# A change to a kernel

A Trainium2 kernel in raw Bass. Each change is traced through the code before it is run; then its result is given, and at the end why.

## The inputs

From the reference program:

~~~python
D_MODEL = 1024
BATCH = 1
SEQ = 1024
DEPTH = 2
GRID_W = 64
CTX_LEN = 256
HEAD_DIM = 64
GROUP_HEADS = 4
GROUP_WIDTH = GROUP_HEADS * HEAD_DIM
N_MIXERS = 4
MIX_WIDTH = N_MIXERS * GROUP_WIDTH
KV_HEADS = 2
KV_GROUPS = GROUP_HEADS // KV_HEADS
KV_WIDTH = KV_HEADS * HEAD_DIM
GDN_CONV = 3
GDN_CHUNK = 64
HGRN_CHUNK = 16
Q_BLOCK = 128
WINDOW = 128
ROPE_THETA = 10000.0
D_FF = 2816
FFN_CONV = 3
N_MOD = 6
EPS = 1e-6
NEG = -1e30
F32 = jnp.float32
IN_SIZES = (
    3 * GROUP_WIDTH,
    GROUP_WIDTH,
    2 * GROUP_HEADS,
    2 * GROUP_HEADS,
    GROUP_WIDTH,
    2 * KV_WIDTH,
    GROUP_WIDTH,
    2 * KV_WIDTH,
    GROUP_WIDTH,
    2 * GROUP_WIDTH,
    GROUP_WIDTH,
    GROUP_WIDTH,
)
IN_WIDTH = sum(IN_SIZES)
kernel_name = 'hybrid_parallel_heads_dit_block'
_drawn_inputs = setup_inputs
def setup_inputs(seed: int = 0) -> dict:
    key = jax.random.key(seed)
    ks = jax.random.split(key, 25)
    def normal(k, shape, scale):
        return jax.random.normal(k, shape, F32) * scale
    def gain(k, shape):
        return 1.0 + 0.05 * jax.random.normal(k, shape, F32)
    dt = jnp.exp(jax.random.uniform(ks[14], (DEPTH, 2, GROUP_HEADS), F32, math.log(1e-3), math.log(1e-1)))
    return {
        'x': normal(ks[0], (BATCH, SEQ, D_MODEL), 1.0),
        'c': normal(ks[1], (BATCH, D_MODEL), 1.0),
        'ctx': normal(ks[2], (BATCH, CTX_LEN, D_MODEL), 1.0),
        'c_ctx': normal(ks[3], (D_MODEL,), 1.0),
        'ada_w': normal(ks[4], (DEPTH, D_MODEL, N_MOD * D_MODEL), D_MODEL ** -0.5),
        'ada_b': normal(ks[5], (DEPTH, N_MOD * D_MODEL), 0.02),
        'norm_pre_mix': gain(ks[6], (DEPTH, D_MODEL)),
        'norm_post_mix': gain(ks[7], (DEPTH, D_MODEL)),
        'norm_pre_ffn': gain(ks[8], (DEPTH, D_MODEL)),
        'norm_post_ffn': gain(ks[9], (DEPTH, D_MODEL)),
        'w_in': normal(ks[10], (DEPTH, D_MODEL, IN_WIDTH), D_MODEL ** -0.5),
        'w_out': normal(ks[11], (DEPTH, MIX_WIDTH, D_MODEL), MIX_WIDTH ** -0.5),
        'gdn_conv_w': normal(ks[12], (DEPTH, GDN_CONV, 3 * GROUP_WIDTH), GDN_CONV ** -0.5),
        'gdn_a_log': jnp.log(jax.random.uniform(ks[13], (DEPTH, 2, GROUP_HEADS), F32, 1.0, 16.0)),
        'gdn_dt_bias': dt + jnp.log(-jnp.expm1(-dt)),
        'gdn_norm': gain(ks[15], (DEPTH, HEAD_DIM)),
        'attn_q_norm': gain(ks[16], (DEPTH, HEAD_DIM)),
        'attn_k_norm': gain(ks[17], (DEPTH, HEAD_DIM)),
        'swa_sink': normal(ks[18], (DEPTH, GROUP_HEADS), 0.5),
        'hgrn_lb_raw': normal(ks[19], (DEPTH, 2, GROUP_WIDTH), 0.5),
        'hgrn_norm': gain(ks[20], (DEPTH, HEAD_DIM)),
        'ffn_w_up': normal(ks[21], (DEPTH, D_MODEL, 2 * D_FF), D_MODEL ** -0.5),
        'ffn_conv_w': normal(ks[22], (DEPTH, FFN_CONV, 2 * D_FF), FFN_CONV ** -0.5),
        'ffn_conv_b': normal(ks[23], (DEPTH, 2 * D_FF), 0.02),
        'ffn_w_down': normal(ks[24], (DEPTH, D_FF, D_MODEL), D_FF ** -0.5),
    }
def setup_inputs(seed=0):
    import zlib
    import numpy as np
    out = dict(_drawn_inputs(seed))
    spreads = {}
    factors = {'gdn_norm': 2.953,
     'attn_q_norm': 8.0,
     'attn_k_norm': 8.0,
     'swa_sink': 59.076,
     'hgrn_lb_raw': 7.213,
     'hgrn_norm': 2.904,
     'ffn_conv_b': 4.096}
    for name, (base, spread) in spreads.items():
        noise = np.random.default_rng([zlib.crc32(name.encode()), seed]).standard_normal(out[name].shape)
        drawn = base * np.exp(spread * noise) if base else spread * noise
        out[name] = jnp.asarray(drawn.astype(out[name].dtype))
    for name, factor in factors.items():
        out[name] = (out[name] * factor).astype(out[name].dtype)
    return out
~~~

## The kernel

This version passes the check below. Parts that the changes do not touch are left out, as marked.

~~~python
from contextlib import ExitStack
import numpy as np
import concourse.bass as bass
from concourse import mybir
ALU = mybir.AluOpType
ACT = mybir.ActivationFunctionType
F32 = mybir.dt.float32
F32R = mybir.dt.float32r
U32 = mybir.dt.uint32
BF16 = mybir.dt.bfloat16
AX_X = mybir.AxisListType.X
P = 128
D_MODEL = 1024
SEQ = 1024
CTX = 256
T = SEQ + CTX
# ... lines 17 to 19 left out
KD = D_MODEL // P
# ... lines 21 to 23 left out
FG = 2
# ... lines 25 to 68 left out
C_SIN = C_COS + SEQ
NC = C_SIN + SEQ
# ... lines 71 to 73 left out
def constants():
# ... lines 75 to 96 left out
    pos = np.arange(SEQ)
# ... lines 98 to 100 left out
    c[:, C_COS:C_COS + SEQ] = np.cos(ang.astype(np.float64))[:, pair].T
    c[:, C_SIN:C_SIN + SEQ] = np.sin(ang.astype(np.float64))[:, pair].T * np.where(i % 2, 1, -1)[:, None]
    return c
class Chip:
# ... lines 105 to 115 left out
    def twin(self, stack, name, shape):
        whole = self.sb(stack, name, shape)
        offset = self.nc.sbuf_base - 4 * int(np.prod(shape[1:]))
# ... lines 119 to 125 left out
    def mark(self, name):
        if name not in self.lent:
            if len(self.lent) == len(self.marks):
                self.marks.append(Mark(self.sem(self.whole, f"mark{len(self.marks)}")))
            self.lent[name] = self.marks[len(self.lent)]
        return self.lent[name]
# ... lines 132 to 143 left out
        self.sem, self.base = sem, 0
    def at(self, n):
        return self.base + n
# ... lines 147 to 207 left out
def combine_gain(dve, k, layer, m, own):
    part = k.all_mods[:, (layer * N_MOD + m) * KD:(layer * N_MOD + m + 1) * KD, :]
# ... lines 210 to 214 left out
    dve.tensor_tensor(part, part, widen(k.all_vecs[:, layer, col:col + KD], 2), ALU.mult).then_inc(own, 1)
    dve.wait_ge(own, 1)
    dve.sem_inc(own, -1)
def token_parts(n):
    return [(0, SEQ, 0)] + ([(SEQ, n, 1)] if n > SEQ else [])
# ... lines 220 to 361 left out
        for lo, w in SEGS:
# ... lines 363 to 394 left out
def input_projection_phase(k, a, layer):
    with k.phase() as st:
        w_hi = k.sb(st, "w_hi", [P, 2, KD, P], F32R)
        raw, w_lo = k.twin(st, "w_raw", [P, 2, KD, P])
        assert layer == 0 or k.nc.sbuf_base == k.factor_at
# ... lines 400 to 408 left out
        n_own = SEQ if layer == DEPTH - 1 else T
        whole_pairs = T_GQ // 2
        item, start = ITEM[layer], ITEM_START[layer]
# ... lines 412 to 416 left out
        norm = Norm(k, st, T, 0, 1, sq, acc, k.factor if layer else out[:, 0, :], ps[1], ada=a["ada_first"] if layer == 0 else None)
        if layer == 0:
# ... lines 419 to 426 left out
        def load(sp, s, tile):
            sp.wait_ge(w_free[s], 1)
            sp.sem_inc(w_free[s], -1)
            sp.dma_start(raw[:, s], a["w_in"][layer, tile]).then_inc(w_in[s], 16)
        def load_item(act, s, tile):
            act.wait_ge(ada_free[s], 1)
            act.sem_inc(ada_free[s], -1)
            act.dma_start(ada_w[:, s], a[f"ada_rest{layer}"][tile]).then_inc(ada_in[s], 16)
# ... lines 435 to 503 left out
        with k.nc.Block() as block:
            @block.sync
            def _(sp):
# ... lines 507 to 509 left out
                if layer == 0:
# ... lines 511 to 520 left out
            def _(pe):
                if layer == 0:
# ... lines 523 to 534 left out
            def _(dve):
# ... lines 536 to 558 left out
                for l, m in ((0, 2), (0, 4), (0, 5), (1, 1)) if layer == 0 else ((1, 2), (1, 4), (1, 5)):
# ... lines 560 to 599 left out
def conv_parts(n):
    return [(0, SEQ)] + ([(SEQ, n)] if n > SEQ else [])
def gate_phase(k, o, oT_tile, z_tile, gain_col, n, ahead=None):
    with k.phase() as st:
# ... lines 604 to 610 left out
        with k.nc.Block() as block:
# ... lines 612 to 629 left out
            def _(pe):
                for s in range(2):
                    pe.wait_ge(sq_done.sem, sq_done.at(s + 1))
                    for lo, w in SEGS[0:2 if n == SEQ else 3]:
# ... lines 634 to 653 left out
def gdn_rows_phase(k, qkv, bg):
    with k.phase() as st:
        sq = k.sb(st, "sq", [P, 4, T])
        ps = [k.banks(st, f"ps{s}", 3) for s in range(2)]
        factors = k.sb(st, "factors", [P, 4, T])
        lin, soft = k.sb(st, "lin", [HD, T]), k.sb(st, "soft", [HD, T])
        r = [factors[:, j, :] for j in range(4)]
# ... lines 661 to 746 left out
def gdn_mixer_phase(k, qkv, bg_rows, out, with_ctx):
    with k.phase() as st:
# ... lines 749 to 759 left out
        last = [bg_rows[:, 2 * P * d:2 * P * (d + 1)].rearrange("q (r a f) -> q r a f", r=2, a=2) for d in range(2)]
# ... lines 761 to 769 left out
        after = k.sb(st, "after", [P, 2, NT, H])
# ... lines 771 to 820 left out
        def wants(c):
            return with_ctx or c < SEQ // P
# ... lines 823 to 1493 left out
def gdn_group(k, a, layer, with_ctx):
# ... lines 1495 to 1500 left out
    def first_out_tile(sp):
        sp.dma_start(k.out_first[:, :, :], a["w_out"][layer, 0]).then_inc(k.out_ahead.sem, 16)
    gate_phase(k, k.oT[:, 0:2, :], 0, T_Z, V_GNORM, T if with_ctx else SEQ, first_out_tile)
def hgrn_mixer_phase(k, o, with_ctx):
    with k.phase() as st:
# ... lines 1506 to 1523 left out
        blocks = NT if with_ctx else SEQ // P
# ... lines 1525 to 1960 left out
def hgrn_group(k, with_ctx, ahead):
    with k.phase() as st:
        o = k.sb(st, "mixed_h", [P, 1, 2, T])
        hgrn_mixer_phase(k, o[:, 0], with_ctx)
        gate_phase(k, o[:, 0], 6, T_HG, V_HNORM, T if with_ctx else SEQ, ahead)
# ... lines 1966 to 1973 left out
class RowsAhead:
    def __init__(self, k, tiles, x, swapped, v):
        self.k, self.tiles, self.x, self.swapped, self.v = k, tiles, x, swapped, v
    def load(self, eng):
        k = self.k
        for j in range(3):
            rows = k.rows[self.tiles[j]]
            eng.dma_start(self.x[j], rows).then_inc(k.x_ahead[j].sem, 16)
            for e in range(2):
                eng.dma_start(self.swapped[j][e:P:2, 0:SEQ], rows[1 - e:P:2, 0:SEQ]).then_inc(k.swapped_ahead[j].sem, 16)
    def load_values(self, eng):
        eng.dma_start(self.v, self.k.rows[self.tiles[3]]).then_inc(self.k.v_ahead.sem, 16)
# ... lines 1986 to 1991 left out
def attention_rows_phase(k, rows, normed, extra, QA, QB, KA, KB, VO):
    with k.phase() as st:
# ... lines 1994 to 2002 left out
        cos, sin = k.table[:, 3 * P:3 * P + SEQ], k.table[:, 3 * P + SEQ:]
# ... lines 2004 to 2008 left out
        with k.nc.Block() as block:
# ... lines 2010 to 2061 left out
            def _(dve):
                def partner(j):
                    dve.wait_ge(k.table_ahead.sem, k.table_ahead.at(16))
                    dve.wait_ge(k.swapped_ahead[j].sem, k.swapped_ahead[j].at(32))
                    if normed:
                        dve.scalar_tensor_tensor(swapped[j][:, 0:SEQ], swapped[j][:, 0:SEQ], k.vec(swapped_gains[j]), sin,
                                                 ALU.mult, ALU.mult).then_inc(sin_done.sem, 1)
                    else:
                        dve.tensor_tensor(swapped[j][:, 0:SEQ], swapped[j][:, 0:SEQ], sin, ALU.mult).then_inc(sin_done.sem, 1)
                def plain(j):
                    dve.wait_ge(k.x_ahead[j].sem, k.x_ahead[j].at(16))
                    dve.tensor_tensor(x[j][:, 0:SEQ], x[j][:, 0:SEQ], cos, ALU.mult).then_inc(cos_done.sem, 1)
                def itself(j):
                    dve.wait_ge(sq_done.sem, sq_done.at(j + 1))
                    dve.scalar_tensor_tensor(x[j][:, 0:SEQ], x[j][:, 0:SEQ], k.vec(gains[j]), cos, ALU.mult, ALU.mult)\
                        .then_inc(cos_done.sem, 1)
                    dve.tensor_scalar(x[j][:, SEQ:T], x[j][:, SEQ:T], k.vec(gains[j]), None, ALU.mult).then_inc(context_done.sem, 1)
                def together(j):
                    dve.wait_ge(sin_done.sem, sin_done.at(j + 1))
                    dve.wait_ge(cos_done.sem, cos_done.at(j + 1))
                    dve.tensor_tensor(x[j][:, 0:SEQ], x[j][:, 0:SEQ], swapped[j][:, 0:SEQ], ALU.add).then_inc(added.sem, 1)
# ... lines 2083 to 2172 left out
def query_blocks(window, with_ctx):
    near_ctx = SEQ // P
    blocks = []
    for b in range(2):
        for h in range(H):
# ... lines 2178 to 2181 left out
            else:
# ... lines 2183 to 2192 left out
                for c in range(4 * b, 4 * b + 4):
                    lo, hi = max(c - 1, 0), min(c + 1, 7)
                    bands = (((512, 1),) if c > 0 else ()) + (((512 + P * (c + 1 - lo), 2),) if c < 7 else ())
                    maxima.append((h, P * c, [(SEQ, CTX, 256), (P * lo, P * (hi + 1 - lo), 512)], bands,
                                   256, 512 + P * (hi + 1 - lo)))
            blocks.append(Queries(h // 2, [h], q0, 512, units, maxima))
    if with_ctx:
        for g in range(2):
            units = [[(near_ctx + j, 2 * g + x, SEQ, CTX, CTX * x, CTX * x, ()) for x in range(2)] for j in range(2)]
            maxima = [(2 * g + x, SEQ + P * i, [(SEQ, CTX, 256)], (), 256, 512) for x in range(2) for i in range(2)]
            blocks.append(Queries(g, [2 * g, 2 * g + 1], SEQ, CTX, units, maxima))
# ... lines 2204 to 2438 left out
def attention_groups(k, a, with_ctx):
    with k.phase() as st:
# ... lines 2441 to 2443 left out
        assert k.nc.sbuf_base == k.table_at
# ... lines 2445 to 2454 left out
class Refresh:
    def __init__(self, k, segs, orders, m_gate, m_shift, m_scale, y, sq1, sq2, acc1, acc2, r1, r2, sums):
        self.k, self.segs, self.orders = k, segs, orders
        self.m_gate, self.m_shift, self.m_scale = m_gate, m_shift, m_scale
        self.y, self.sq1, self.sq2, self.acc1, self.acc2, self.r1, self.r2, self.sums = (
            y, sq1, sq2, acc1, acc2, r1, r2, sums)
        for m in self.names:
            k.mark(m)
    names = ("sq1_done acc1_done sum1_done ln1_done r1_done scaled x_added sq2_done acc2_done sum2_done ln2_done r2_done "
             "h_done hi_done lo_done").split()
    def mark(self, name):
        return self.k.mark(name)
    def mod(self, m, s, t):
        c = 1 if self.segs[s][0] >= SEQ else 0
        return self.k.mods[:, m * KD + t, c:c + 1]
    def cols(self, s):
        lo, w = self.segs[s]
        return slice(lo, lo + w)
    def square1(self, act, s, p, src):
        w = self.segs[s][1]
        sq1_done, acc1_done, sum1_done = (self.mark(m) for m in "sq1_done acc1_done sum1_done".split())
        if p == 0:
            if s >= 2:
                act.wait_ge(sum1_done.sem, sum1_done.at(s - 1))
            into = self.acc1[:, s % 2, 0:w]
# ... lines 2480 to 2484 left out
    def add1(self, dve, s, p):
        w = self.segs[s][1]
        sq1_done, acc1_done = self.mark("sq1_done"), self.mark("acc1_done")
        dve.wait_ge(sq1_done.sem, sq1_done.at(8 * s + p + 1))
        if p:
            acc = self.acc1[:, s % 2, 0:w]
# ... lines 2491 to 2493 left out
    def sum1(self, pe, s):
        w = self.segs[s][1]
# ... lines 2496 to 2499 left out
        pe.matmul(self.sums[0][:, 0:w], self.k.const(C_ONES), self.acc1[:, s % 2, 0:w], start=True, stop=True)\
            .then_inc(sum1_done.sem, 1)
    def ln1(self, act, s):
        w = self.segs[s][1]
        sum1_done, ln1_done, scaled = (self.mark(m) for m in "sum1_done ln1_done scaled".split())
        act.wait_ge(sum1_done.sem, sum1_done.at(s + 1))
        if s:
            act.wait_ge(scaled.sem, scaled.at(8 * s))
        act.activation(self.r1[:, 0:w], self.sums[0][:, 0:w], ACT.Ln, scale=1.0 / D_MODEL, bias=self.k.eps[:, 0:1])\
            .then_inc(ln1_done.sem, 1)
    def exp1(self, act, s):
        w = self.segs[s][1]
        ln1_done, r1_done = self.mark("ln1_done"), self.mark("r1_done")
        act.wait_ge(ln1_done.sem, ln1_done.at(s + 1))
        act.activation(self.r1[:, 0:w], self.r1[:, 0:w], ACT.Exp, scale=-0.5).then_inc(r1_done.sem, 1)
    def scale_y(self, dve, s, p):
        w, t = self.segs[s][1], self.orders[s][p]
        r1_done, scaled = self.mark("r1_done"), self.mark("scaled")
        dve.wait_ge(r1_done.sem, r1_done.at(s + 1))
        y = self.y(s, t)
        dve.scalar_tensor_tensor(y, y, self.mod(self.m_gate, s, t), self.r1[:, 0:w], ALU.mult, ALU.mult)\
            .then_inc(scaled.sem, 1)
    def add_x(self, dve, s, p):
        t = self.orders[s][p]
        scaled, x_added = self.mark("scaled"), self.mark("x_added")
        x = self.k.xT[:, t, self.cols(s)]
        dve.wait_ge(scaled.sem, scaled.at(8 * s + p + 1))
        dve.tensor_tensor(x, x, self.y(s, t), ALU.add).then_inc(x_added.sem, 1)
    def square2(self, act, s, p):
        w, t = self.segs[s][1], self.orders[s][p]
        x_added, sq2_done, acc2_done, sum2_done = (self.mark(m) for m in "x_added sq2_done acc2_done sum2_done".split())
        act.wait_ge(x_added.sem, x_added.at(8 * s + p + 1))
        if p == 0:
            if s:
                act.wait_ge(sum2_done.sem, sum2_done.at(s))
            into = self.acc2[:, 0:w]
        else:
            if s or p >= 3:
                act.wait_ge(acc2_done.sem, acc2_done.at(7 * s + max(p - 2, 0)))
            into = self.sq2[:, p % 2, 0:w]
        act.activation(into, self.k.xT[:, t, self.cols(s)], ACT.Square).then_inc(sq2_done.sem, 1)
    def add2(self, dve, s, p):
        w = self.segs[s][1]
        sq2_done, acc2_done = self.mark("sq2_done"), self.mark("acc2_done")
        dve.wait_ge(sq2_done.sem, sq2_done.at(8 * s + p + 1))
        if p:
            if p > 1:
                dve.wait_ge(acc2_done.sem, acc2_done.at(7 * s + p - 1))
            dve.tensor_tensor(self.acc2[:, 0:w], self.acc2[:, 0:w], self.sq2[:, p % 2, 0:w], ALU.add)\
                .then_inc(acc2_done.sem, 1)
    def sum2(self, pe, s):
        w = self.segs[s][1]
        acc2_done, sum2_done, ln2_done = self.mark("acc2_done"), self.mark("sum2_done"), self.mark("ln2_done")
        pe.wait_ge(acc2_done.sem, acc2_done.at(7 * s + 7))
        if s:
            pe.wait_ge(ln2_done.sem, ln2_done.at(s))
# ... lines 2556 to 2587 stand in the diff
        dve.scalar_tensor_tensor(self.k.h[:, t, self.cols(s)], self.k.xT[:, t, self.cols(s)],
                                 self.mod(self.m_scale, s, t), self.factor2_of(s), ALU.mult, ALU.mult)\
            .then_inc(h_done.sem, 1)
# ... lines 2591 to 2599 stand in the diff
        hi_done, lo_done = self.mark("hi_done"), self.mark("lo_done")
        dve.wait_ge(hi_done.sem, hi_done.at(8 * s + t + 1))
        dve.scalar_tensor_tensor(self.k.lo[:, t, self.cols(s)], self.k.h[:, t, self.cols(s)],
                                 self.mod(self.m_shift, s, t), self.k.hi[:, t, self.cols(s)].bitcast(F32),
                                 ALU.add, ALU.subtract).then_inc(lo_done.sem, 1)
    def close(self):
        n = len(self.segs)
        for name in self.names:
            per = {"acc1_done": 7, "acc2_done": 7, "sum1_done": 1, "ln1_done": 1, "r1_done": 1, "sum2_done": 1,
                   "ln2_done": 1, "r2_done": 1}.get(name, 8)
            self.k.mark(name).base += per * n
def segment_products(pe, place, w, rhs, cols, n_k, wait=None):
    for t in range(n_k):
        if wait is not None:
            wait(t)
        for i, (a, b) in enumerate(((0, 0), (1, 0), (0, 1))):
            mm = pe.matmul(place, w[a][:, t, :], rhs[b][:, t, cols],
                           start=(t == 0 and i == 0), stop=(t == n_k - 1 and i == 2))
# ... lines 2618 to 2631 stand in the diff
        wd_raw, wd_lo = k.twin(st, "wd_raw", [P, FG, D_MODEL])
        g_hi, at_g = k.sb(st, "g_hi", [P, 2, FG, T], F32R), k.nc.sbuf_base
        at_g -= 4 * 2 * FG * T
        g_whole, g_lo = k.twin(st, "g_whole", [P, 2, FG, T])
        y = k.sb(st, "y", [P, 2, T])
        at_y = k.nc.sbuf_base - 4 * 2 * T
        ps = [k.banks(st, f"ps{s}", 3) for s in range(2)]
        spare = k.banks(st, "spare", 2)
        sums = [spare[:, 0:512], spare[:, 512:1024]]
# ... lines 2641 to 2656 stand in the diff
        acc1, acc2 = over("acc1", [P, 2, 512], at_y), over("acc2", [P, 512], at_y + 4096)
        r1, r2 = over("r1", [P, 512], at_y + 6144), over("r2", [P, 512], at_y + 8192)
        by_tile = "p (t m) -> p t m"
        w_raw, w_hi, w_lo = ([u[:, 1]] + [d[:, q, :].rearrange(by_tile, m=P) for q in range(2)] + [m[:, :, :]]
                             for u, d, m in ((wu_raw, wd_raw, more_raw), (wu_hi, wd_hi, w_more), (wu_lo, wd_lo, more_lo)))
        if last % 2:
            w_raw, w_hi, w_lo = w_raw[::-1], w_hi[::-1], w_lo[::-1]
        instances = [(s, p, orders[s][p]) for s in range(last + 1) for p in tiles]
        end = len(instances)
        loads, load_of, held, last_use = [], {}, {}, {}
        for i, (s, p, t) in enumerate(instances):
            if held.get(t % 4) != t:
                loads.append((t, last_use.get(t % 4)))
                held[t % 4] = t
            load_of[i] = max(j for j, (tile, _) in enumerate(loads) if tile == t)
            last_use[t % 4] = i
        fresh = {min(i for i in load_of if load_of[i] == j): j for j in range(len(loads))}
        w_in = [k.mark(f"out_w_in{q}") for q in range(4)]
        w_hi_done, w_lo_done, o_hi_done, o_lo_done, out_done, evicted, spilled = (
            k.mark(m) for m in "w_hi_done w_lo_done o_hi_done o_lo_done out_done evicted spilled".split())
        ref = Refresh(k, segs, orders, 2, 3, 4, mixed,
                      sq1, sq2, acc1, acc2, r1, r2, sums)
        sq1_done, x_added, lo_done = k.mark("sq1_done"), k.mark("x_added"), k.mark("lo_done")
        wu_in, wu_free, wu_pool, wu_pe = (k.sems(st, s, 2) for s in ("wu_in", "wu_free", "wu_pool", "wu_pe"))
# ... lines 2681 to 2693 left out
        last_raw, last_hi, last_lo = (x[:, :, :, :].rearrange(whole) for x in (wu_raw, wu_hi, wu_lo))
        def place_of(i):
            w = segs[instances[i][0]][1]
            at = 512 * (i % 4 // 2)
            return ps[i % 2][:, at:at + w]
        def cols(s):
            lo, w = segs[s]
# ... lines 2701 to 2703 left out
        def load_up(sp, j, u, s):
            sp.wait_ge(wu_free[s], 1)
            sp.sem_inc(wu_free[s], -1)
            sp.dma_start(wu_raw[:, s], a["w_up"][layer, s * KF + j * FG + u]).then_inc(wu_in[s], 16)
        def load_down(sp, j):
            for u in range(FG):
                sp.wait_ge(wd_free[u], 1)
                sp.sem_inc(wd_free[u], -1)
                sp.dma_start(wd_raw[:, u], a["w_down"][layer, j * FG + u]).then_inc(wd_in[u], 16)
        def close_layer(sp):
            for t in tiles:
                sp.dma_start(k.h[:, t, 0:n], k.x_dram[:, t, 0:n]).then_inc(x_back.sem, 16)
            if layer == DEPTH - 1:
                for t in tiles:
                    wait_closed(sp, t)
                    sp.dma_start(a["out"][:, t, :], k.xT[:, t, 0:SEQ]).then_inc(stored.sem, 16)
                sp.wait_ge(stored.sem, stored.at(16 * KD))
        def load_last_down(sp):
            for u in range(FG):
                sp.wait_ge(wu_free[u], 1)
                sp.sem_inc(wu_free[u], -1)
                sp.dma_start(last_raw[:, u], a["w_down"][layer, (N_FG - 1) * FG + u]).then_inc(wd_in[u], 16)
        def sync_group(sp, j, first=False, last=False):
            if not first:
                load_down(sp, j - 1)
            for s in range(2):
                load_up(sp, j, 1, s)
            if not last:
                for s in range(2):
                    load_up(sp, j + 1, 0, s)
# ... lines 2734 to 2740 stand in the diff
                        pe.wait_ge(wu_pe[s], 1)
                        pe.sem_inc(wu_pe[s], -1)
                        pe.wait_ge(ps_free[s], 1)
                        pe.sem_inc(ps_free[s], -1)
                    mm = segment_products(pe, ps[s][:, lo:lo + w], (wu_hi[:, s], wu_lo[:, s]), (k.hi, k.lo), cols(g), KD,
                                          lambda t: pe.wait_ge(lo_done.sem, lo_done.at(8 * g + t + 1)))
                    if g == len(segs) - 1:
                        mm.then_inc(up_act[s], 1)
            for s in range(2):
                tensor_tile(pe, s)
        def tensor_tile(pe, s):
            pe.wait_ge(wu_pe[s], 1)
            pe.sem_inc(wu_pe[s], -1)
            pe.wait_ge(ps_free[s], 1)
            pe.sem_inc(ps_free[s], -1)
            split_products(pe, ps[s], (wu_hi[:, s], wu_lo[:, s]), (k.hi, k.lo), KD, n).then_inc(up_act[s], 1)
        def tensor_up(pe):
            for u in range(FG):
                for s in range(2):
                    tensor_tile(pe, s)
        def tensor_down(pe, parity, w=(wd_hi, wd_lo)):
# ... lines 2762 to 2766 left out
            for o in range(KD):
                s, cols = o % 2, slice(o * P, (o + 1) * P)
                weights, g = [x[:, :, cols] for x in w], (g_hi[:, parity], g_lo[:, parity])
                if o == 1:
                    pe.wait_ge(spare_free, 1)
                    pe.sem_inc(spare_free, -1)
                    for at in range(0, SEQ, 512):
                        mm = segment_products(pe, spare[:, at:at + 512], weights, g, slice(at, at + 512), FG)
                    if n > SEQ:
                        pe.wait_ge(ps_free[1], 1)
                        pe.sem_inc(ps_free[1], -1)
                        mm = segment_products(pe, ps[1][:, SEQ:n], weights, g, slice(SEQ, n), FG)
# ... lines 2779 to 2783 left out
        def round_up(act, s):
            act.wait_ge(wu_in[s], 16)
            act.sem_inc(wu_in[s], -16)
            act.activation(wu_hi[:, s], wu_raw[:, s], ACT.Copy).then_inc(own["act"], 1)
# ... lines 2788 to 2854 left out
        def vector_down(dve, first=False, last_group=False):
# ... lines 2856 to 2865 left out
            for o in range(KD):
                s = o % 2
                if o == 1:
                    dve.wait_ge(spare_dve, 1)
                    dve.sem_inc(spare_dve, -1)
                    add(o, spare[:, :], 0, SEQ)
                    dve.sem_inc(spare_free, 1)
                    if n > SEQ:
                        add(o, ps[1][:, SEQ:n], SEQ, n)
# ... lines 2875 to 2897 left out
        def close_rows(dve):
            dve.wait_ge(froot_done.sem, froot_done.at(1))
            dve.wait_ge(x_back.sem, x_back.at(16 * KD))
            for t in tiles:
# ... lines 2902 to 2922 left out
        def rest_up(pool, s):
            pool.wait_ge(wu_pool[s], 1)
            pool.sem_inc(wu_pool[s], -1)
            pool.tensor_tensor(wu_lo[:, s], wu_raw[:, s], wu_hi[:, s].bitcast(F32), ALU.subtract)\
# ... lines 2927 to 2956 left out
                    rest_down(pool)
                pool.wait_ge(hi_pool, 1)
                pool.sem_inc(hi_pool, -1)
                pool.tensor_tensor(g_lo[:, parity, u, 0:n], g_whole[:, parity, u, 0:n],
                                   g_hi[:, parity, u, 0:n].bitcast(F32), ALU.subtract).then_inc(own["pool"], 1)
                pool.wait_ge(own["pool"], 1)
                pool.sem_inc(own["pool"], -1)
                pool.sem_inc(g_pe, 1)
        with k.nc.Block() as block:
            @block.sync
            def _(sp):
                def spill(s):
                    sp.wait_ge(x_added.sem, x_added.at(8 * s + 8))
                    sp.dma_start(k.x_dram[:, :, cols(s)], k.xT[:, :, cols(s)]).then_inc(spilled.sem, 16)
                for j, (t, before) in enumerate(loads):
                    if j >= 12 and j % 4 == 0:
                        spill(j // 4 - 3)
                    if before is not None:
# ... lines 2975 to 2982 stand in the diff
                    spill(s)
                sp.wait_ge(out_done.sem, out_done.at(end))
                sync_group(sp, 0, first=True)
                with sp.Fori(0, N_FG // 2 - 1) as i:
                    for b in range(2):
                        sync_group(sp, i * 2 + (1 + b))
                sync_group(sp, N_FG - 2)
                sync_group(sp, N_FG - 1, last=True)
                load_last_down(sp)
                close_layer(sp)
            @block.tensor
            def _(pe):
                for i, (s, p, t) in enumerate(instances):
                    pe.wait_ge(w_lo_done.sem, w_lo_done.at(load_of[i] + 1))
                    if i >= 4:
                        pe.wait_ge(sq1_done.sem, sq1_done.at(i - 3))
                    def halves(u):
# ... lines 3000 to 3010 stand in the diff
                    for b in range(2):
                        tensor_up(pe)
                        tensor_down(pe, b)
                tensor_down(pe, 0, (last_hi, last_lo))
                pe.wait_ge(facc_done.sem, facc_done.at(KD - 1))
                for lo, w in SEGS:
                    if lo < n:
                        mm = pe.matmul(ps[0][:, lo:lo + w], k.const(C_ONES), facc[:, lo:lo + w], start=True, stop=True)
                mm.then_inc(fsum_done.sem, 1)
                if layer < DEPTH - 1:
                    pe.wait_ge(f_done.sem, f_done.at(KD))
                    for t in tiles:
                        pe.wait_ge(xsq_done.sem, xsq_done.at(t + 1))
                        for lo, w in SEGS:
                            mm = pe.matmul(ps[1][:, lo:lo + w], k.const(C_ONES), y[:, t % 2, lo:lo + w],
                                           start=(t == 0), stop=(t == KD - 1))
                        mm.then_inc(xpart_done.sem, 1)
            @block.scalar
            def _(act):
                def round_o(s, t):
                    act.activation(k.hi[:, t, cols(s)], k.oT[:, t, cols(s)], ACT.Copy).then_inc(o_hi_done.sem, 1)
                def evict(i):
                    s, p, t = instances[i]
                    act.wait_ge(out_done.sem, out_done.at(i + 1))
                    if s >= 2:
                        act.wait_ge(x_added.sem, x_added.at(8 * s - 8))
                    act.activation(mixed(s, t), place_of(i), ACT.Copy).then_inc(evicted.sem, 1)
                    ref.square1(act, s, p, place_of(i))
                for t in tiles:
                    round_o(0, t)
                act.wait_ge(w_hi_done.sem, w_hi_done.at(1))
                for j in (1, 2, 3):
                    q = loads[j][0] % 4
                    act.wait_ge(w_in[q].sem, w_in[q].at(16 * nth_in(j)))
# ... lines 3045 to 3068 stand in the diff
                with act.Fori(0, N_FG // 2 - 1) as i:
                    for b in range(2):
                        scalar_group(act, i * 2 + (1 + b), 1 - b)
                scalar_group(act, N_FG - 2, 1)
                scalar_group(act, N_FG - 1, 0, last=True)
                round_down(act, last_hi, last_raw)
                for o in tiles:
                    act.wait_ge(f_done.sem, f_done.at(o + 1))
                    if o > 2:
                        act.wait_ge(facc_done.sem, facc_done.at(o - 2))
                    act.activation(y[:, o % 2, 0:n] if o else facc, f[:, o, 0:n], ACT.Square).then_inc(fsq_done.sem, 1)
                    act.wait_ge(fsq_done.sem, fsq_done.at(o + 1))
                    for lo, hi, c in token_parts(n):
                        ins = act.activation(f[:, o, lo:hi], f[:, o, lo:hi], ACT.Identity, scale=k.mods[:, 5 * KD + o, c:c + 1])
                    ins.then_inc(fmod_done.sem, 1)
                act.preload_act_table_set("natural_log_exp_and_others")
                act.wait_ge(fsum_done.sem, fsum_done.at(1))
                act.activation(froot, ps[0][:, 0:n], ACT.Ln, scale=1.0 / D_MODEL, bias=k.eps[:, 0:1]).then_inc(fln_done.sem, 1)
                act.wait_ge(fln_done.sem, fln_done.at(1))
                act.activation(froot, froot, ACT.Exp, scale=-0.5).then_inc(froot_done.sem, 1)
                if layer < DEPTH - 1:
                    for t in tiles:
# ... lines 3091 to 3101 left out
            def _(dve):
                def rest_o(s, t):
                    dve.wait_ge(o_hi_done.sem, o_hi_done.at(8 * s + t + 1))
                    dve.tensor_tensor(k.o_lo[:, t, cols(s)], k.oT[:, t, cols(s)], k.hi[:, t, cols(s)].bitcast(F32),
                                      ALU.subtract).then_inc(o_lo_done.sem, 1)
                def rest_w(j):
                    q = loads[j][0] % 4
                    dve.wait_ge(w_hi_done.sem, w_hi_done.at(j + 1))
                    dve.tensor_tensor(w_lo[q], w_raw[q] if j else k.out_first[:, :, :], w_hi[q].bitcast(F32), ALU.subtract)\
                        .then_inc(w_lo_done.sem, 1)
                for s in range(2):
                    dve.sem_inc(ps_free[s], 1)
                    dve.sem_inc(wd_free[s], 1)
                for t in tiles:
                    rest_o(0, t)
                    if t == 0:
                        rest_w(0)
                rest_w(1)
                rest_w(2)
                for i, (s, p, t) in enumerate(instances):
# ... lines 3122 to 3148 stand in the diff
                    if u < KD:
                        ref.scale_y(dve, last, u)
                    if 1 <= u <= KD:
# ... lines 3152 to 3163 stand in the diff
                        ref.lower(dve, last, u - 2)
                for u in range(KD - 2, KD):
                    ref.lower(dve, last, u)
                dve.sem_inc(spare_free, 1)
                vector_up(dve)
                vector_up(dve)
                dve.wait_ge(spilled.sem, spilled.at(16 * (last + 1)))
                vector_down(dve, first=True)
                vector_up(dve)
                vector_down(dve)
                with dve.Fori(0, N_FG // 2 - 1) as i:
                    for b in range(2):
                        vector_up(dve)
                        vector_down(dve)
                vector_down(dve, last_group=True)
                close_rows(dve)
                dve.wait_ge(spare_free, 1)
                dve.sem_inc(spare_free, -1)
                for s in range(2):
# ... lines 3183 to 3187 left out
            def _(pool):
# ... lines 3189 to 3191 left out
                    q = loads[j][0] % 4
                    if j == 0:
                        pool.wait_ge(k.out_ahead.sem, k.out_ahead.at(16))
                        pool.tensor_copy(w_hi[q], k.out_first[:, :, :]).then_inc(w_hi_done.sem, 1)
                        return
                    if j == 4:
                        pool.wait_ge(w_hi_done.sem, w_hi_done.at(4))
                    pool.wait_ge(w_in[q].sem, w_in[q].at(16 * nth_in(j)))
                    pool.tensor_copy(w_hi[q], w_raw[q]).then_inc(w_hi_done.sem, 1)
                def first_up(s):
                    pool.wait_ge(wu_in[s], 16)
                    pool.sem_inc(wu_in[s], -16)
                    pool.tensor_copy(wu_hi[:, s], wu_raw[:, s]).then_inc(own["pool"], 1)
                    pool.wait_ge(own["pool"], 1)
                    pool.sem_inc(own["pool"], -1)
                    pool.tensor_tensor(wu_lo[:, s], wu_raw[:, s], wu_hi[:, s].bitcast(F32), ALU.subtract)\
                        .then_inc(own["pool"], 1)
                    pool.wait_ge(own["pool"], 1)
                    pool.sem_inc(own["pool"], -1)
# ... lines 3211 to 3219 stand in the diff
                        pool_group(pool, 1 - b)
                pool_group(pool, 1)
                pool_group(pool, 0, last=True)
                rest_down(pool, last_hi, last_raw, last_lo)
                close_by_pool(pool)
                for s in range(2):
                    pool.wait_ge(y_free[s], 1)
                    pool.sem_inc(y_free[s], -1)
        ref.close()
        for q in range(4):
            w_in[q].base += 16 * len([t for t, _ in loads[1:] if t % 4 == q])
        k.out_ahead.base += 16
        for m in (x_back, stored):
            m.base += 16 * KD if m is x_back or layer == DEPTH - 1 else 0
        for m, count in ((x_closed, KD - len(by_pool)), (x_closed_pool, len(by_pool)), (fmod_done, KD), (f_done, KD), (fsq_done, KD), (facc_done, KD - 1), (fsum_done, 1), (fln_done, 1),
                         (froot_done, 1), (fscaled, KD)):
            m.base += count
        if layer < DEPTH - 1:
            for m, count in ((xsq_done, KD), (xpart_done, KD), (xln_done, 1), (xroot_done, 1)):
# ... lines 3239 to 3242 left out
def build(nc, a):
    k = Chip(nc)
    with ExitStack() as st:
# ... lines 3246 to 3266 left out
        for layer in range(DEPTH):
            with_ctx = layer < DEPTH - 1
            n = T if with_ctx else SEQ
            k.vecs, k.lb, k.expa, k.sink = (t[:, layer, :] for t in (k.all_vecs, k.all_lb, k.all_expa, k.all_sink))
            k.mods = k.all_mods[:, layer * N_MOD * KD:(layer + 1) * N_MOD * KD, :]
            with ExitStack() as trunk:
                k.count += 1
                k.oT, k.o_lo = k.h, k.lo = k.twin(trunk, "h_whole", [P, KD, T])
                if layer == 0:
                    k.table_at = k.nc.sbuf_base + 4 * T * (2 * H + 6)
                    k.table = k.nc.alloc_sbuf_tensor_at("trig", [P, NC - N_MIX], F32, offset=k.table_at)
                with ExitStack() as mixers:
                    k.mix = k.sb(mixers, "mix", [P, max(N_MIX - N_BASE, 2 * D_MODEL)], side="right")
                    with ExitStack() as inner:
                        k.hi = k.sb(inner, "h_hi", [P, KD, T], F32R)
                        input_projection_phase(k, a, layer)
                    hgrn_group(k, with_ctx, lambda sp: load_attention_ahead(k, a, sp))
                    attention_groups(k, a, with_ctx)
                    gdn_group(k, a, layer, with_ctx)
                with ExitStack() as inner:
                    k.count += 1
                    k.hi = k.sb(inner, "h_hi", [P, KD, T], F32R)
                    mix_out_ffn_phase(k, a, layer, n)
def layouts(x, c, ctx, c_ctx, ada_w, ada_b, norm_pre_mix, norm_post_mix, norm_pre_ffn, norm_post_ffn,
# ... lines 3291 to 3294 left out
    def tiles(w, n_k):
# ... lines 3296 to 3309 left out
    for l in range(DEPTH):
        w = w_in[l]
        qkv_z, beta, a, rest = w[:, :1024], w[:, 1024:1032], w[:, 1032:1040], w[:, 1040:].copy()
        for at in (0, 512):
            q = rest[:, at:at + 256].reshape(-1, H, HD)[:, heads]
            rest[:, at:at + 256] = q.reshape(-1, 256)
        last = np.zeros((D_MODEL, P), w.dtype)
        last[:, BETA_ROW:BETA_ROW + 8] = beta
        last[:, G_ROW:G_ROW + 8] = a
        ins.append(tiles(np.concatenate([qkv_z, rest, last], 1), KD)[list(TILE_ORDER)])
# ... lines 3320 to 3337 left out
    out["w_out"] = np.stack([tiles(w, KD) for w in np.asarray(w_out)])
    out["w_up"] = np.stack([tiles(w, KD) for w in np.asarray(ffn_w_up)])
# ... lines 3340 to 3342 left out
def kernel(**inputs):
# ... lines 3344 to 3349 left out
    aps["out"] = nc.dram_tensor("out_0_dram", (P, KD, SEQ), F32, kind="ExternalOutput").ap()
# ... lines 3351 to 3353 left out
    return got.transpose(1, 0, 2).reshape(D_MODEL, SEQ).T.reshape(1, SEQ, D_MODEL)
~~~

## The check

Each version is built for the chip and then run in the instruction-level simulator with its race detector on. The run must end, and the outputs must be finite and agree with the reference within bounds. A version can fail by a data race, a semaphore race, a deadlock, NaN or inf, wrong values, a read of memory that it has not written, or a refusal by the build. The simulator fills memory that was never written with NaN and refuses most reads of bytes that still belong to an earlier tile. The race detector takes semaphore waits and drains, with what follows from them, as order. Queue order serves between TensorE's matmuls and transposes, except in the row-tile case below; on another engine it does not order a compute instruction's write after an earlier compute instruction's read, whatever the distance. It also counts as data races, when nothing orders them, two engines on one PSUM bank and 32-partition quadrant, reads included; two matmuls from different row tiles of one tiling mode into one bank and quadrant; and two Pool instructions in which different Q7 cores both read or both write the same 16 partitions, the cores being counted from each operand's start partition. A wait on an engine's compute instruction covers its earlier compute instructions. Most reads of SBUF or PSUM bytes last written under another tensor's name are refused, padding included.

## Change 1, to the kernel above

~~~diff
--- before.py
+++ after.py
@@ -2556,32 +2556,19 @@
         pe.matmul(self.sums[1][:, 0:w], self.k.const(C_ONES), self.acc2[:, 0:w], start=True, stop=True)\
             .then_inc(sum2_done.sem, 1)
     def factor2_of(self, s):
-        w = self.segs[s][1]
-        if self.segs[1][1] == 512:
-            return self.acc1[:, 0, 256:256 + w] if s == 2 else self.r2[:, 0:w]
-        at = 256 * (s % 2)
-        return self.r2[:, at:at + w]
+        return self.r2[:, 0:self.segs[s][1]]
     def ln2(self, act, s):
         w = self.segs[s][1]
         sum2_done, ln2_done, h_done = (self.mark(m) for m in "sum2_done ln2_done h_done".split())
         act.wait_ge(sum2_done.sem, sum2_done.at(s + 1))
         if s:
-            act.wait_ge(h_done.sem, h_done.at(8 * max(s - 1, 1)))
+            act.wait_ge(h_done.sem, h_done.at(8 * s))
         act.activation(self.factor2_of(s), self.sums[1][:, 0:w], ACT.Ln, scale=1.0 / D_MODEL, bias=self.k.eps[:, 0:1])\
             .then_inc(ln2_done.sem, 1)
     def exp2(self, act, s):
         ln2_done, r2_done = self.mark("ln2_done"), self.mark("r2_done")
         act.wait_ge(ln2_done.sem, ln2_done.at(s + 1))
         act.activation(self.factor2_of(s), self.factor2_of(s), ACT.Exp, scale=-0.5).then_inc(r2_done.sem, 1)
-    def factors(self, act, s):
-        if s >= 1:
-            self.ln1(act, s - 1)
-        if s >= 2:
-            self.ln2(act, s - 2)
-        if s >= 1:
-            self.exp1(act, s - 1)
-        if s >= 2:
-            self.exp2(act, s - 2)
     def scale_x(self, dve, s, t):
         r2_done, h_done = self.mark("r2_done"), self.mark("h_done")
         dve.wait_ge(r2_done.sem, r2_done.at(s + 1))
@@ -2591,9 +2578,6 @@
     def upper(self, act, s, t):
         h_done, hi_done = self.mark("h_done"), self.mark("hi_done")
         act.wait_ge(h_done.sem, h_done.at(8 * s + t + 1))
-        if s == 0 and self.segs[1][1] == 512 and t >= KD // 2:
-            x_added = self.mark("x_added")
-            act.wait_ge(x_added.sem, x_added.at(8 + KD // 2))
         act.activation(self.k.hi[:, t, self.cols(s)], self.k.h[:, t, self.cols(s)], ACT.Identity,
                        bias=self.mod(self.m_shift, s, t)).then_inc(hi_done.sem, 1)
     def lower(self, dve, s, t):
@@ -2618,14 +2602,14 @@
     return mm
 def mix_out_ffn_phase(k, a, layer, n):
     with k.phase() as st:
-        hi_at = k.nc.sbuf_base - 4 * KD * T
         f = k.xT
-        segs = [(0, 512), (512, 512), (1024, n - 1024)] if n > SEQ else [(0, 512)] + [(lo, 256) for lo in range(512, n, 256)]
-        wide = segs[1][1] == 512
+        segs = ([(SEQ, n - SEQ)] if n > SEQ else []) + [(0, 512), (512, 512)]
         last = len(segs) - 1
         tiles = range(KD)
         orders = [list(tiles) if s % 2 == 0 else list(reversed(tiles)) for s in range(last + 1)]
+        at_wu = k.nc.sbuf_base
         wu_hi = k.sb(st, "wu_hi", [P, 2, KD, P], F32R)
+        at_wu_raw = k.nc.sbuf_base
         wu_raw, wu_lo = k.twin(st, "wu_raw", [P, 2, KD, P])
         k.factor_at = k.nc.sbuf_base
         wd_hi = k.sb(st, "wd_hi", [P, FG, D_MODEL], F32R)
@@ -2641,16 +2625,13 @@
         def over(name, shape, offset, dt=F32):
             return k.nc.alloc_sbuf_tensor_at(f"{name}_{k.count}", shape, dt, offset=offset)
         factor = k.factor = over("factor", [P, T], k.factor_at)
-        mixed_even, mixed_odd = over("mixed_even", [P, KD, 512], at_g), over("mixed_odd", [P, KD, 256], at_g + 16384)
+        mixed_even = over("mixed_even", [P, KD, 512], at_g)
         odd_low = over("odd_low", [P, KD // 2, 512], at_g + 16384)
-        hi_plain = over("hi_plain", [P, KD, T], hi_at)
+        odd_high = [over("odd_4", [P, 2, 512], at_wu), over("odd_6", [P, 2, 512], at_wu_raw)]
         def mixed(s, t):
-            w = segs[s][1]
-            if s % 2 == 0:
-                return mixed_even[:, t, 0:w]
-            if not wide:
-                return mixed_odd[:, t, 0:w]
-            return odd_low[:, t, :] if t < KD // 2 else hi_plain[:, t, 0:512]
+            if (last - s) % 2 == 0:
+                return mixed_even[:, t, 0:segs[s][1]]
+            return odd_low[:, t, :] if t < KD // 2 else odd_high[t // 2 - 2][:, t % 2, :]
         w_more, more_raw = over("w_more", [P, KD, P], at_g + 24576, F32R), over("more_raw", [P, KD, P], at_g + 28672)
         more_lo = over("more_lo", [P, KD, P], at_g + 28672, F32R)
         sq1, sq2 = over("sq1", [P, 2, 512], at_g + 32768), over("sq2", [P, 2, 512], at_g + 36864)
@@ -2734,7 +2715,7 @@
         def tensor_first_up(pe):
             pe.wait_ge(evicted.sem, evicted.at(end))
             for g, (lo, w) in enumerate(segs):
-                if g == last - 1:
+                if g == last:
                     ref.sum2(pe, last)
                 for s in range(2):
                     if g == 0:
@@ -2975,8 +2956,8 @@
                         sp.wait_ge(out_done.sem, out_done.at(before + 1))
                     if j:
                         sp.dma_start(w_raw[t % 4], a["w_out"][layer, t]).then_inc(w_in[t % 4].sem, 16)
-                    if j == 5:
-                        sp.dma_start(wu_raw[:, 0], a["w_up"][layer, 0]).then_inc(wu_in[0], 16)
+                sp.wait_ge(x_added.sem, x_added.at(8 * last))
+                sp.dma_start(wu_raw[:, 0], a["w_up"][layer, 0]).then_inc(wu_in[0], 16)
                 sp.wait_ge(out_done.sem, out_done.at(end - 3))
                 sp.dma_start(wu_raw[:, 1], a["w_up"][layer, KF]).then_inc(wu_in[1], 16)
                 for s in (last - 1, last):
@@ -3000,11 +2981,10 @@
                         pe.wait_ge(o_lo_done.sem, o_lo_done.at(8 * s + u + 1))
                     segment_products(pe, place_of(i), (w_hi[t % 4], w_lo[t % 4]), (k.hi, k.o_lo), cols(s), KD,
                                      halves if p == 0 else None).then_inc(out_done.sem, 1)
-                    if s >= 2 and p == 0:
-                        ref.sum2(pe, s - 2)
                     if s and p == 0:
                         ref.sum1(pe, s - 1)
-                ref.sum2(pe, last - 1)
+                    if s and p == 5:
+                        ref.sum2(pe, s - 1)
                 ref.sum1(pe, last)
                 tensor_first_up(pe)
                 with pe.Fori(0, N_FG // 2) as i:
@@ -3045,24 +3025,26 @@
                     act.activation(w_hi[q], w_raw[q], ACT.Copy).then_inc(w_hi_done.sem, 1)
                 for i, (s, p, t) in enumerate(instances):
                     evict(i)
-                    if p == 1:
-                        ref.factors(act, s)
-                    if 2 <= p <= 5:
-                        for u in (2 * p - 4, 2 * p - 3):
-                            if s >= 1:
-                                ref.square2(act, s - 1, u)
-                            if s >= 2:
-                                ref.upper(act, s - 2, u)
+                    if s and p == 0:
+                        ref.ln1(act, s - 1)
+                        ref.exp1(act, s - 1)
+                    if s and 1 <= p <= 4:
+                        for u in (2 * p - 2, 2 * p - 1):
+                            ref.square2(act, s - 1, u)
                     if s < last:
                         round_o(s + 1, p)
-                ref.factors(act, last + 1)
+                    if s and p == 5:
+                        ref.ln2(act, s - 1)
+                        ref.exp2(act, s - 1)
+                    if s and p >= 6:
+                        for u in range(4 * p - 24, 4 * p - 20):
+                            ref.upper(act, s - 1, u)
+                ref.ln1(act, last)
+                ref.exp1(act, last)
                 for u in tiles:
                     ref.square2(act, last, u)
-                ref.upper(act, last - 1, 0)
                 ref.ln2(act, last)
                 ref.exp2(act, last)
-                for u in tiles[1:]:
-                    ref.upper(act, last - 1, u)
                 for u in tiles:
                     ref.upper(act, last, u)
                 scalar_group(act, 0, 0, first=True)
@@ -3122,27 +3104,27 @@
                     ref.add1(dve, s, p)
                     if i + 3 in fresh:
                         rest_w(fresh[i + 3])
-                    if s and p == 2:
+                    if s and p == 1:
                         dve.wait_ge(evicted.sem, evicted.at(8 * s))
                         dve.wait_ge(out_done.sem, out_done.at(8 * s))
-                    if 2 <= p <= 5:
-                        group = (2 * p - 4, 2 * p - 3)
-                        if s >= 1:
-                            for u in group:
-                                ref.scale_y(dve, s - 1, u)
-                            for u in group:
-                                ref.add_x(dve, s - 1, u)
-                        if s >= 2:
-                            for u in group:
-                                ref.scale_x(dve, s - 2, u)
-                    if s >= 1 and 2 <= p <= 6:
-                        for u in range(max(2 * p - 5, 0), min(2 * p - 3, KD)):
+                    if s and 1 <= p <= 4:
+                        group = (2 * p - 2, 2 * p - 1)
+                        for u in group:
+                            ref.scale_y(dve, s - 1, u)
+                        for u in group:
+                            ref.add_x(dve, s - 1, u)
+                    if s and 1 <= p <= 5:
+                        for u in range(max(2 * p - 3, 0), min(2 * p - 1, KD)):
                             ref.add2(dve, s - 1, u)
-                    if s >= 2 and 2 <= p <= 6:
-                        for u in range(max(2 * p - 5, 0), min(2 * p - 3, KD)):
-                            ref.lower(dve, s - 2, u)
                     if s < last:
                         rest_o(s + 1, p)
+                    if s and p >= 6:
+                        for u in range(4 * p - 24, 4 * p - 20):
+                            ref.scale_x(dve, s - 1, u)
+                            if u > 1:
+                                ref.lower(dve, s - 1, u - 2)
+                for u in range(KD - 2, KD):
+                    ref.lower(dve, last - 1, u)
                 dve.wait_ge(evicted.sem, evicted.at(end))
                 dve.wait_ge(out_done.sem, out_done.at(end))
                 for u in range(KD + 2):
@@ -3152,12 +3134,6 @@
                         ref.add_x(dve, last, u - 1)
                     if u >= 2:
                         ref.add2(dve, last, u - 2)
-                for u in tiles:
-                    ref.scale_x(dve, last - 1, u)
-                    if u > 1:
-                        ref.lower(dve, last - 1, u - 2)
-                for u in range(KD - 2, KD):
-                    ref.lower(dve, last - 1, u)
                 for u in tiles:
                     ref.scale_x(dve, last, u)
                     if u > 1:
@@ -3211,9 +3187,8 @@
                     pool.sem_inc(wu_pe[s], 1)
                 for j in (0, *range(4, len(loads))):
                     weights(j)
-                    if j == 7:
-                        first_up(0)
-                first_up(1)
+                for s in range(2):
+                    first_up(s)
                 pool_group(pool, 0, first=True)
                 with pool.Fori(0, N_FG // 2 - 1) as i:
                     for b in range(2):
~~~

### Trace

1. The hunks, in order.
   - `factor2_of`, `ln2`: one r2 buffer; the `h_done` wait becomes 8·s. `factors` is removed.
   - `upper`: drops an `x_added` wait.
   - `segs`: context first. Layer 0 gets (1024,256),(0,512),(512,512), so last=2. Layer 1 gets (0,512),(512,512), so last=1.
   - `mixed`: new overlays `odd_4` on wu_hi and `odd_6` on wu_raw; `mixed_odd` and `hi_plain` go.
   - `tensor_first_up`: `sum2(last)` moves to g==last.
   - sync: the wu_raw[:,0] load moves behind `x_added` 8·last.
   - PE: `sum2(s-1)` at p==5.
   - ACT: one-segment lag for ln1/exp1, square2, ln2/exp2 and upper.
   - DVE: one-segment lag for scale_y, add_x, add2, scale_x and lower; the old tail for last-1 shrinks to tiles 6 and 7.
   - Pool: both `first_up` calls come after all weights.

2. Overlay bytes. `odd_4` is [P,2,512] F32, 4096 bytes, exactly wu_hi[:,0]; `odd_6` likewise covers wu_raw[:,0]. Tiles 4 and 5 map to entry 0, tiles 6 and 7 to entry 1. `odd_low` ends at at_g+24576, where w_more begins. Odd segments are always 512 wide: s=1 in layer 0, s=0 in layer 1. Do the FFN weights overwrite them early? The DMA into wu_raw[:,0] waits for `x_added.at(8 * last)`, by which time the odd segment's add_x calls are done. Pool's write of wu_hi[:,0] waits on wu_in[0], set by that DMA. The overlays are safe.

3. Reuse of mixed_even in layer 0: evict for s=2 waits `x_added.at(8 * s - 8)` = 8, all of segment 0. Layer 1 has no s=2. This closes.

4. Weight slots. In layer 1 last%2 is 1, so the slot list is reversed and wu_raw[:,1] is slot 3. Segment 1 runs tiles 7 to 0, and tile 3 is instance end−4. `out_done.at(end - 3)` covers it. In layer 0 slot 0 last holds tile 4, also instance end−4. Spills: 16 loads in layer 0 give one at j=12 plus two, three in all; 12 loads in layer 1 give two. The DVE wait of 16·(last+1) is met.

5. ACT against DVE in a middle segment. At p=1, DVE does scale_y and add_x for tiles 0 and 1, and ACT squares them. At p=2 ACT's square of tile 3 waits for acc2 count 1, which DVE's add2 of tile 1 supplies after the square of tile 2 or sooner. At p=5 DVE finishes add2 of tile 7, PE runs `sum2(s-1)`, and ACT's ln2 follows. PE's p=5 product precedes sum2, so DVE's `add1` is not held by it. No cycle appears here.

6. Overwriting o. scale_x writes k.h in cols(s-1), whose bytes PE read as o_lo. DVE waited for `out_done.at(8 * s)` at p==1. ACT's `upper` writes k.hi after evict has waited for later out_done counts. Both are ordered.

7. Does every segment get eight `lower` calls? The loop body reads
   `if s and p >= 6:` with `for u in range(4 * p - 24, 4 * p - 20):`, then scale_x(s-1,u) and, `if u > 1`, `lower(dve, s - 1, u - 2)`.
   At p=6, u is 0 to 3: lower 0, 1. At p=7, u is 4 to 7: lower 2, 3, 4, 5. Tiles 6 and 7 are left over. The remainder is `for u in range(KD - 2, KD): ref.lower(dve, last - 1, u)`, indented outside the instance loop, so it runs once and for last−1 only.

8. Layer 1: last−1 is 0, so segment 0 is completed. Layer 0: during s=1 segment 0 gets tiles 0 to 5; during s=2 segment 1 gets tiles 0 to 5; the remainder gives segment 1 its tiles 6 and 7. Nothing issues `lower(0,6)` or `lower(0,7)`. The final loops handle segment `last` = 2. No other shown code issues lower.

9. Consequence in layer 0. `tensor_first_up` at g=0 (columns 1024 to 1279) waits `lo_done.at(8 * g + t + 1)`: t=6 needs 7, t=7 needs 8. Segment 0 gives only 6, but `lower(1,0)` and `lower(1,1)` on DVE raise the count to 7 and 8, as their h and hi are available. The waits pass for the wrong segment. PE then reads k.lo[:, 6, 1024:1280] through `rhs[b]` with b=1.

10. Who wrote those bytes last? `k.oT, k.o_lo = k.h, k.lo = k.twin(...)`: h and lo lie on the same bytes as two tensors. rest_o wrote them as lo; then scale_x(0,6) wrote them as k.h. The in-place `lower` that would write them as lo is missing. PE's read under lo therefore meets bytes last written under h, which the check refuses. The DVE write is ordered ahead by the later lo_done, so this is no data race. The body of twin is left out, but its offset computation and the distinct F32R use point to a second name.

11. Further on: at g=1, t=6 the wait is for 15. Before segment 2 only 14 lowers exist (6+8). Segment 2's scale_x needs exp2(last), hence ln2(last), hence `sum2(last)`, which PE issues only at g==last. PE waits on itself through ACT and DVE: a certain hang if the earlier read were let through. It lies behind the g=0 reads in PE's program order.

12. Layer 0 is expected to fail on every schedule because two context tiles never receive their low parts. The first event met is PE's read at g=0, t=6 of bytes still belonging to h; the hang at g=1 comes second, and would be the outcome only if the twin's name were not distinguished.

Verdict before the run: it reads memory that it has not written, or goes out of bounds (chance of passing: 3 in 100).

### Result

The version read memory that it had not written, or went out of bounds.

~~~text
RuntimeError: Attempt to read data for sbuf tensor h_whole_rest_2_109 (id: 19) accessed memory that's potentially conflicting with
  - h_whole_2 (line 115, 
~~~

## Trying a fix

Steps 7 to 10 found this. `h_whole_rest_2_109` is evidently the twin read as `k.lo`, and `h_whole_2` the whole written as `k.h`, both with `k.count` 2, layer 0's FFN phase. Every segment before the last needs `lower` for tiles 6 and 7, at its own close.

~~~diff
--- before.py
+++ after.py
@@ -3124,6 +3124,7 @@
                             if u > 1:
                                 ref.lower(dve, s - 1, u - 2)
-                for u in range(KD - 2, KD):
-                    ref.lower(dve, last - 1, u)
+                    if s and p == KD - 1:
+                        for u in range(KD - 2, KD):
+                            ref.lower(dve, s - 1, u)
                 dve.wait_ge(evicted.sem, evicted.at(end))
                 dve.wait_ge(out_done.sem, out_done.at(end))
~~~

At p=7 all eight `scale_x` calls of segment s-1 come first, so ACT can supply `hi_done` for tiles 6 and 7. `lo_done` then reaches 8, 16 and 24 in layer 0, in segment order, and PE gets to `sum2(last)`, which also removes the predicted hang. Layer 1 keeps its order. The risk is a second fault in the new overlays or in the reversed weight slots, which layer 1 now uses; the printed waits appear to cover both. Chance of passing: 87 in 100.

The patched version passed the check.

The run confirms the count: each segment gets eight `lower` calls, and the predicted hang is gone; no chip ran the patched version. It cures the fault and keeps the shorter lag, with no wait added beyond those that the `lower` calls themselves make. The try's "both with `k.count` 2, layer 0's FFN phase" guesses at left-out naming: the twin is allocated in `trunk`, before the mixers and before `k.count += 1` of the FFN's `inner`.

## Why change 1 failed

The check's rule decides: most reads of SBUF or PSUM bytes last written under another tensor's name are refused, this matmul's read among them, even where a wait orders the write before it. Before the change, the loop made all eight `lower` calls for segment s-2 at p=2 to 6, and the code after it served last-1 and last.

A chip would be harmed too (not run): by the code, PE would multiply h in place of the low part, then wait at g=1 for 15 where 14 can come before its own `sum2(last)`.

The trace in hindsight. The forecast before the first run was right, by the real cause. Steps 7 and 8 decided it, and they hold. Step 9's count of 7 and 8 explains why a refused read comes before any hang. Step 10 rested on the left-out body of `twin`; the message settles that the two tensors carry separate names. The hang of step 11 recounts correctly but was not run; in the patched version segments 0 and 1 give 16 against the 15 awaited. The pass also supports steps 2 to 6 on overlays, slots and ordering, in the simulator only.

To carry over. When a software pipeline's lag is shortened and a per-segment tail is left outside the segment loop, count the calls for each segment with the largest segment number, and check whether a later segment's increments can satisfy the missing segment's counted waits.
